# A change to a kernel

A Trainium2 kernel in raw Bass. Each change is traced through the code before it is run; then its result is given, and at the end why.

## The inputs

From the reference program:

~~~python
D_MODEL = 1024
BATCH = 1
SEQ = 2048
DEPTH = 1
D_MIX = D_MODEL
D_MLSTM = D_MIX // 2
D_CONV = D_MIX - D_MLSTM
N_MLSTM_HEADS = 4
HEAD_DIM = D_MLSTM // N_MLSTM_HEADS
CONV_WIDTH = 3
CHUNK = 128
N_EXPERTS = 16
N_GROUPS = 4
EXPERTS_PER_GROUP = N_EXPERTS // N_GROUPS
TOP_K = 2
D_FF_EXPERT = D_MODEL // 2
EXPERT_BLOCK = 128
LN_EPS = 1e-5
ALPHA = (2 * DEPTH) ** 0.25
BETA = (8 * DEPTH) ** -0.25
OFF_Q = 0
OFF_K = OFF_Q + D_MLSTM
OFF_V = OFF_K + D_MLSTM
OFF_O = OFF_V + D_MLSTM
OFF_I = OFF_O + D_MLSTM
OFF_F = OFF_I + N_MLSTM_HEADS
OFF_B = OFF_F + N_MLSTM_HEADS
OFF_C = OFF_B + D_CONV
OFF_X = OFF_C + D_CONV
P_IN = OFF_X + D_CONV
kernel_name = "hybrid_mlstm_shortconv_grouped_moe_deepnorm"
_drawn_inputs = setup_inputs
def setup_inputs(seed: int = 0) -> dict:
    key = jax.random.key(seed)
    ks = jax.random.split(key, 16)
    f32 = jnp.float32
    x = jax.random.normal(ks[0], (BATCH, SEQ, D_MODEL), f32)
    col_scale = jnp.ones((P_IN,), f32).at[OFF_V:OFF_O].set(BETA).at[OFF_X:P_IN].set(BETA)
    w_in = jax.random.normal(ks[1], (DEPTH, D_MODEL, P_IN), f32) * (D_MODEL ** -0.5) * col_scale
    b_in = (0.02 * jax.random.normal(ks[2], (DEPTH, P_IN), f32)).at[:, OFF_F:OFF_B].add(
        jnp.linspace(3.0, 6.0, N_MLSTM_HEADS, dtype=f32))
    conv_w = jax.random.normal(ks[3], (DEPTH, CONV_WIDTH, D_CONV), f32) * (CONV_WIDTH ** -0.5)
    mh_norm_g = 1.0 + 0.02 * jax.random.normal(ks[4], (DEPTH, D_MLSTM), f32)
    w_out = jax.random.normal(ks[5], (DEPTH, D_MIX, D_MODEL), f32) * (D_MIX ** -0.5) * BETA
    ln_mix_g = 1.0 + 0.02 * jax.random.normal(ks[6], (DEPTH, D_MODEL), f32)
    ln_mix_b = 0.02 * jax.random.normal(ks[7], (DEPTH, D_MODEL), f32)
    router_w = jax.random.normal(ks[8], (D_MODEL, N_EXPERTS), f32) * (D_MODEL ** -0.5)
    router_b = 0.01 * jax.random.normal(ks[9], (N_EXPERTS,), f32)
    w_gate = jax.random.normal(ks[10], (DEPTH, N_EXPERTS, D_MODEL, D_FF_EXPERT), f32) * (D_MODEL ** -0.5)
    w_up = jax.random.normal(ks[11], (DEPTH, N_EXPERTS, D_MODEL, D_FF_EXPERT), f32) * (D_MODEL ** -0.5)
    w_down = jax.random.normal(ks[12], (DEPTH, N_EXPERTS, D_FF_EXPERT, D_MODEL), f32) * (D_FF_EXPERT ** -0.5) * BETA
    ln_moe_g = 1.0 + 0.02 * jax.random.normal(ks[13], (DEPTH, D_MODEL), f32)
    ln_moe_b = 0.02 * jax.random.normal(ks[14], (DEPTH, D_MODEL), f32)
    return {"x": x, "w_in": w_in, "b_in": b_in, "conv_w": conv_w, "mh_norm_g": mh_norm_g, "w_out": w_out,
            "ln_mix_g": ln_mix_g, "ln_mix_b": ln_mix_b, "router_w": router_w, "router_b": router_b,
            "w_gate": w_gate, "w_up": w_up, "w_down": w_down, "ln_moe_g": ln_moe_g, "ln_moe_b": ln_moe_b}
def setup_inputs(seed=0):
    import zlib
    import numpy as np
    out = dict(_drawn_inputs(seed))
    spreads = {}
    factors = {'mh_norm_g': 3.752, 'ln_moe_g': 2.744, 'ln_moe_b': 2.873}
    for name, (base, spread) in spreads.items():
        noise = np.random.default_rng([zlib.crc32(name.encode()), seed]).standard_normal(out[name].shape)
        drawn = base * np.exp(spread * noise) if base else spread * noise
        out[name] = __import__('jax').numpy.asarray(drawn.astype(out[name].dtype))
    for name, factor in factors.items():
        out[name] = (out[name] * factor).astype(out[name].dtype)
    return out
~~~

## The kernel

This version passes the check below. Parts that the changes do not touch are left out, as marked.

~~~python
import concourse.bass as bass
from concourse import mybir
from contextlib import ExitStack
P = 128
F32 = mybir.dt.float32
F32R = mybir.dt.float32r
BF16 = mybir.dt.bfloat16
I32 = mybir.dt.int32
ALU = mybir.AluOpType
ACT = mybir.ActivationFunctionType
AX_ = mybir.AxisListType
LN_EPS = 1e-5
# ... lines 13 to 18 left out
COLS = 3
LIST_TILES = (5, 5, 5, 3)
# ... lines 21 to 30 left out
def wait_apart(engine, carrier, sem, value):
    engine.wait_ge(sem, value)
    engine.sem_inc(carrier, 1)
class Kept:
    pass
class Order:
    def __init__(self, engine, sem, per_turn, before=0):
        self.engine, self.sem, self.per_turn, self.before, self.n = engine, sem, per_turn, before, 0
    def step(self, instruction):
        self.n += 1
        instruction.then_inc(self.sem, 1)
    def due(self, turn=0):
        return self.sem, turn * self.per_turn + self.before + self.n
    def wait(self, turn=0):
        self.engine.wait_ge(*self.due(turn))
# ... lines 46 to 48 left out
RT = 4
# ... lines 50 to 54 left out
    v.lg, v.masked, v.first, v.second, v.key, v.prod = (b[:, k * n:(k + 1) * n] for k in range(6))
# ... lines 56 to 60 left out
    v.x1_ready = keep.x1_ready
# ... lines 62 to 71 left out
def routing_constants(pool, keep, ii, own_sem, S):
    own = Order(pool, own_sem, 0)
# ... lines 74 to 95 left out
        own.step(pool.affine_select(out=keep.fold[:], in_=keep.fold[:], compare_op=ALU.not_equal, fill=1.0,
                                    base=-TW * k, pattern=[[-1, N_EXPERTS]], channel_multiplier=1))
    own.step(pool.affine_select(out=keep.before, in_=keep.ones, compare_op=ALU.is_gt, fill=0.0, base=0,
                                pattern=[[1, P]], channel_multiplier=-1))
    own.wait()
def turn_rows(pe, keep, v, n, t, rows):
    pe.wait_ge(v.x1_ready, n * RT + t + 1)
# ... lines 103 to 109 left out
def turned_rows(engine, v, n, t, half):
# ... lines 111 to 113 left out
    engine.activation(dst, src, ACT.Copy).then_inc(v.taken[half], 1)
# ... lines 115 to 124 left out
def logits_taken(act, keep, v, n):
    act.wait_ge(v.logits_ps, n + 1)
    act.activation(v.partial, v.logits[:], ACT.Identity, bias=keep.router_b[:, 0:1]).then_inc(v.partial_done, 1)
# ... lines 128 to 133 left out
def exponentials(act, v, n):
    act.wait_ge(v.centred, n + 1)
    act.activation(v.lg, v.lg, ACT.Exp).then_inc(v.expd, 1)
# ... lines 137 to 152 left out
def centred_logits(dve, keep, v, own, turn, n):
# ... lines 154 to 158 left out
    dve.tensor_tensor(by_token(v.lg), raw, spread(mx, RT, N_EXPERTS), ALU.subtract).then_inc(v.centred, 1)
def choices(dve, keep, v, own, turn, n):
# ... lines 161 to 191 left out
    for top, oh in ((t1, v.first), (t2, v.second)):
# ... lines 193 to 199 left out
    dve.tensor_tensor(v.both[:], v.first, v.second, ALU.add).then_inc(v.chosen, 1)
    own.step(dve.tensor_tensor(v.last_class[:], v.first.rearrange("p (t e) -> p t e", t=RT)[:, :, NE - 1],
# ... lines 202 to 206 left out
    for k, oh in enumerate((v.first, v.second)):
# ... lines 208 to 210 left out
def ranks(dve, keep, v, own, turn, n):
# ... lines 212 to 219 left out
    for k, oh in enumerate((v.first, v.second)):
        do(dve.tensor_tensor(v.prod, oh, v.rank[:], ALU.mult))
        do(dve.tensor_reduce(v.pair_rank[:, k * RT:(k + 1) * RT], by_token(v.prod), AX_.X, ALU.add))
    dve.sem_inc(v.ranked, 1)
# ... lines 224 to 229 left out
def mixer(nc, keep, x, w_in, b_in, conv_w, mh_g, w_out, ln_g, ln_b, router_w, router_b, x1_dram, acc_dram, rows_dram,
          n_groups, alpha):
    S, D = x.shape
# ... lines 233 to 236 left out
    GT = BANK
    NG = S // GT
    NT = GT // P
    KC = D // P
# ... lines 241 to 250 left out
    NB = 9
    ST = 2 * NB
# ... lines 253 to 257 left out
    SLOT = {}
    for c in range(NT):
        for k in range(3):
            n = 3 * c + k
            SLOT[(8 + n // 2, 2 * (n % 2))] = ("S1", "S2", "S3")[k], c
    LAST_Y = 14
    SLOT[(LAST_Y, 0)] = "Y", NT - 1
    for t in range(NT):
        SLOT[(15 + t // 2, 2 * (t % 2))] = "X", t
# ... lines 267 to 277 left out
    with ctx:
# ... lines 279 to 292 left out
        CUR = keep.conv_or_residual
        CT = CUR[:, 0:NT * GT].rearrange("p (t n) -> p t n", t=NT)
        U = CUR[:, NT * GT:].rearrange("p (t n) -> p t n", t=NT)
        R = CUR[:, 0:NT * D].rearrange("p (t n) -> p t n", t=NT)
        lnb = keep.ln_bias
# ... lines 298 to 300 left out
        IG, FF, BR, CM = (sb(n, [NH, GT]) for n in ("row_i", "row_f", "row_b", "row_max"))
# ... lines 302 to 305 left out
        NAT = sb("columns", [P, NT, 4, NH])
# ... lines 307 to 316 left out
        lstat = sb("ln_stats", [P, NT, 2, 6])
        lmv = sb("ln_mean_var", [P, NT, 2])
        lrs = sb("ln_rstd", [P, NT])
# ... lines 320 to 324 left out
        eps = sb("eps", [P, 1])
# ... lines 326 to 328 left out
        lng = sb("ln_gain", [P, D])
# ... lines 330 to 359 left out
        x_in = [sem(f"x_rows_in{k}") for k in range(2)]
        xt_ps = sem("xT_in_psum")
# ... lines 362 to 377 left out
        dt_done = sem("decay_matrix_ready")
# ... lines 379 to 394 left out
        lvar_done = sem("ln_var_ready")
        ln_gained = sem("ln_gain_applied")
        ln_done = sem("ln_normalised")
        x1_out, xa_out = sem("x1_stored"), sem("alpha_x1_stored")
        dve_own = sem("dve_own")
        act_own = sem("act_own")
        pool_own = sem("pool_own")
        pool_idle = sem("pool_wait_carrier")
        dve_idle = sem("dve_wait_carrier")
# ... lines 404 to 413 left out
        def _(sp):
            def load_stage(g, stage, after):
                n = g * ST + stage + after * ST
                if after or stage:
                    sp.wait_ge(split_l, n - 1)
                sp.dma_start(raw[:, stage % 2], w_view(stage)).then_inc(raw_in[stage % 2], 16)
            for t in range(NT):
                sp.dma_start(R[:, t], x[t * P:(t + 1) * P]).then_inc(first_x[t], 16)
            sp.dma_start(wgr[:], w_in[:, OFF_I:OFF_B].rearrange("(c p) n -> p c n", p=P)).then_inc(gates_w_in, 16)
            load_stage(0, 0, 0)
# ... lines 424 to 430 left out
            for dst, row in ((bv, b_in[2 * DM:3 * DM]), (bo, b_in[3 * DM:4 * DM]), (lng, ln_g), (lnb, ln_b)):
                sp.dma_start(dst[:], row.partition_broadcast(P)).then_inc(consts_in, 16)
            sp.wait_ge(router_zero, 1)
# ... lines 434 to 440 stand in the diff
                        sp.wait_ge(exps_in, g + 1)
                        sp.dma_start(rows_dram[0:NH], IG[:]).then_inc(max_out, 16)
                    if stage == 5:
                        sp.wait_ge(zero_out, 4 * 16)
                        sp.sem_inc(sp_idle, 1)
# ... lines 446 to 449 left out
                        sp.dma_start(rows_dram[NH:NH + 1, 0:NH * NT].rearrange("a (h c) -> (a h) c", h=NH), SPR[:])\
                          .then_inc(decay_out, 16)
                    if stage == 6:
# ... lines 453 to 459 stand in the diff
            own = Order(pool, pool_own, POOL_TURN)
            pool.memset(ident[:], 0.0).then_inc(consts_made, 1)
            pool.memset(mask[:], 0.0).then_inc(consts_made, 1)
# ... lines 463 to 467 left out
            routing_constants(pool, keep, XN[:, 0, 0:P].bitcast(I32), stay_own, S)
            pool.memset(XN[:, 0], 0.0).then_inc(stay_made, 1)
            pool.wait_ge(stay_made, 1)
# ... lines 471 to 477 stand in the diff
                wait_apart(pool, pool_idle, max_in, (g + 1) * 16)
                pool.wait_ge(consts_made, 4)
# ... lines 480 to 496 stand in the diff
                    wait_apart(pool, pool_idle, v.x1_ready, g * NT + t + 1)
                    row = g * GT + t * P
                    pool.dma_start(x1_dram[bass.ds(row, P)], R[:, t]).then_inc(x1_out, 16)
                wait_apart(pool, pool_idle, x1_out, (g + 1) * NT * 16)
                for t in range(NT):
                    wait_apart(pool, pool_idle, v.turned, g * NT + t + 1)
                    own.step(pool.tensor_scalar(R[:, t], R[:, t], alpha, None, ALU.mult))
# ... lines 504 to 514 stand in the diff
            def split_stage(g, stage, after):
                n = g * ST + stage + after * ST
                use = g * NB + stage // 2 + after * NB
                act.wait_ge(raw_in[stage % 2], (use + 1) * 16)
                if stage % 2:
                    act.wait_ge(acc_full, g * FULL + stage // 2 * NT + after * FULL)
                else:
                    act.wait_ge(stage_used, use)
                act.activation(wh[:, stage % 2], raw[:, stage % 2], ACT.Copy).then_inc(split_h, 1)
            def take(g, stage, tiles):
                b = stage // 2
                if b not in BY_ACT or stage % 2 == 0:
                    if b == BB and stage % 2:
                        for t in tiles:
                            act.wait_ge(dve_out, g * N_DVE + dve_count(BB) * NT + t + 1)
                            act.activation(yTh[:, NH + t], YC[t % 2], ACT.Copy).then_inc(ych_done, 1)
                    return
                for t in tiles:
                    act.wait_ge(acc_full, g * FULL + b * NT + t + 1)
                    if b == QB:
                        act.activation(qT[:, t], acc[t][:], ACT.Identity, bias=bq[:, t:t + 1]).then_inc(act_out, 1)
                    else:
                        if t == 0:
                            act.wait_ge(xa_out, g * NT * 16)
                        act.activation(CT[:, t], acc[t][:], ACT.Identity, bias=bc_[:, t:t + 1]).then_inc(act_out, 1)
            def xt_tile(g, t, after):
                act.wait_ge(xt_ps, g * NT + t + 1 + after * NT)
                for k in range(2):
                    ins = act.activation(xTh[:, 4 * k:4 * k + 4, t * P:(t + 1) * P],
                                         aux[2 * (t % 2) + k][:].rearrange("p (c n) -> p c n", c=4), ACT.Copy)
                ins.then_inc(xt_h, 1)
            def sigmoid_o(g, t):
                act.wait_ge(dve_out, g * N_DVE + dve_count(OB) * NT + t + 1)
                own.step(act.activation(OG[:, t], OG[:, t], ACT.Exp, scale=-1.0))
                own.wait(g)
                own.step(act.activation(OG[:, t], OG[:, t], ACT.Ln, bias=1.0))
                own.wait(g)
                act.activation(OG[:, t], OG[:, t], ACT.Exp, scale=-1.0).then_inc(o_gate, 1)
            def extra(g, what, c, routed):
                if what == "S1":
                    if c == 0:
                        act.wait_ge(masked, (g + 1) * NH)
                        if routed:
                            act.wait_ge(v.ranked, g)
                    act.wait_ge(s1_ps, g * NT + c + 1)
                    for h in range(NH):
                        ins = act.activation(DT[:, h], MB[:, h, c], ACT.Exp,
                                             bias=NAT[:, c, 3, h:h + 1])
                    ins.then_inc(dt_done, 1)
                if what == "Y" or (what == "S1" and c > 0):
# ... lines 565 to 567 left out
                    for h in range(NH):
                        ins = act.activation(yTh[:, h, cy * P:(cy + 1) * P], a[:, h * P:(h + 1) * P],
                                             ACT.Copy, scale=mhg[:, h:h + 1])
                    ins.then_inc(yh_done, 1)
                if what == "S2":
                    act.wait_ge(num_ps, g * NT + c + 1)
                    act.wait_ge(y_ps, g * NT + c)
                    for h in range(NH):
                        o = (h % 2) * W
                        ins = act.activation(NU[:, h], aux[2 + h // 2][:, o:o + W], ACT.Copy,
                                             scale=NAT[:, c, 0, h:h + 1])
                    ins.then_inc(inter_done, 1)
                    act.wait_ge(var_done, g * NT + c + 1)
                    own.step(act.activation(rstd[:], mv[:, :, 1], ACT.Ln, bias=eps[:, 0:1]))
                    own.wait(g)
                    act.activation(rstd[:], rstd[:], ACT.Exp, scale=-0.5).then_inc(rs_done, 1)
# ... lines 584 to 591 left out
            act.activation(gate_run[0], wgr[:, :, 0:NH], ACT.Copy)
            act.activation(gate_run[1], wgr[:, :, NH:], ACT.Copy).then_inc(gates_w_split, 1)
            for t in range(NT // 2, NT):
                xt_tile(0, t, 0)
# ... lines 596 to 606 stand in the diff
                        own.wait(g)
                        act.activation(CM[:], CM[:], ACT.Ln, bias=1.0).then_inc(f_log, 1)
                    if stage == 3:
                        act.wait_ge(exps_in, g + 1)
                        act.activation(ROWS[0:NH], ROWS[0:NH], ACT.Exp)
                        act.activation(ROWS[32:32 + NH], ROWS[32:32 + NH], ACT.Exp, scale=-1.0)
                        act.activation(ROWS[64:64 + NH], ROWS[64:64 + NH], ACT.Exp)
# ... lines 614 to 627 stand in the diff
                        for t in range(2 * stage - 2, 2 * stage):
                            for half in range(2):
                                turned_rows(act, v, g - 1, t, half)
                    if routed and stage == 3:
# ... lines 632 to 637 stand in the diff
                own.step(act.activation(lrs[:], lrs[:], ACT.Exp, scale=-0.5))
                own.wait(g)
# ... lines 640 to 650 stand in the diff
            def split_stage(g, stage, after):
                n = g * ST + stage + after * ST
                dve.wait_ge(split_h, n + 1)
                dve.tensor_tensor(wl[:, stage % 2], raw[:, stage % 2], wh[:, stage % 2].bitcast(F32),
                                  ALU.subtract).then_inc(split_l, 1)
            def take(g, stage, tiles):
                b = stage // 2
                if stage % 2 == 0 or b in BY_ACT:
                    return
                for t in tiles:
                    dve.wait_ge(acc_full, g * FULL + b * NT + t + 1)
                    a = acc[t][:]
                    ah = acc[t][:].rearrange("p (h n) -> p h n", h=NH)
                    if b == KB:
                        dve.tensor_scalar(kT[:, t], a, bk[:, t:t + 1], DH ** -0.5, ALU.add, ALU.mult)\
                           .then_inc(dve_out, 1)
                    elif b == VB:
                        dve.tensor_tensor(V[:, t, :, 0:DH], ah, bv[:].rearrange("p (h n) -> p h n", h=NH),
                                          ALU.add).then_inc(dve_out, 1)
                    elif b == OB:
                        dve.tensor_tensor(OG[:, t], a, bo[:], ALU.add).then_inc(dve_out, 1)
                    elif b == XB:
                        dve.scalar_tensor_tensor(out=U[:, t, 2:], in0=a, scalar=bx[:, t:t + 1], in1=CT[:, t],
                                                 op0=ALU.add, op1=ALU.mult).then_inc(dve_out, 1)
                    elif b == BB:
                        if t > 1:
                            dve.wait_ge(conv_done, g * NT + t - 1)
                        dve.scalar_tensor_tensor(out=YC[t % 2], in0=a, scalar=bb[:, t:t + 1], in1=CT[:, t],
                                                 op0=ALU.add, op1=ALU.mult).then_inc(dve_out, 1)
                        if t:
                            y_conv_low(g, t - 1)
                        if t == NT - 1:
                            y_conv_low(g, t)
                    else:
                        n0 = (b - OUT0) * BANK
                        if b == OUT0:
                            dve.wait_ge(res_in[t], (g + 1) * 16)
                        dve.scalar_tensor_tensor(out=R[:, t, n0:n0 + BANK], in0=R[:, t, n0:n0 + BANK], scalar=alpha,
                                                 in1=a, op0=ALU.mult, op1=ALU.add).then_inc(dve_out, 1)
                if stage >= 2 * OUT0 + 1:
                    k = b - OUT0
                    dve.wait_ge(dve_out, g * N_DVE + dve_count(b) * NT + tiles.stop)
                    for t in tiles:
                        ins = dve.bn_stats(lstat[:, t, k], R[:, t, k * BANK:(k + 1) * BANK])
                    own.step(ins)
# ... lines 696 to 706 left out
            def y_conv_low(g, t):
                dve.wait_ge(ych_done, g * NT + t + 1)
                dve.tensor_tensor(yTl[:, NH + t], YC[t % 2], yTh[:, NH + t].bitcast(F32), ALU.subtract)\
                   .then_inc(conv_done, 1)
            def xt_tile(g, t, after):
                dve.wait_ge(xt_h, g * NT + t + 1 + after * NT)
                for k in range(2):
                    sl = (slice(None), slice(4 * k, 4 * k + 4), slice(t * P, (t + 1) * P))
                    ins = dve.tensor_tensor(xTl[sl], aux[2 * (t % 2) + k][:].rearrange("p (c n) -> p c n", c=4),
                                            xTh[sl].bitcast(F32), ALU.subtract)
                ins.then_inc(xt_done, 1)
            def extra(g, what, c):
                if what == "S1":
# ... lines 720 to 722 left out
                    dve.wait_ge(dt_done, g * NT + c + 1)
                    dve.tensor_tensor(DT[:], DT[:], aux[1][:].rearrange("p (h n) -> p h n", h=NH),
                                      ALU.mult).then_inc(pt_done, 1)
                if what == "Y" or (what == "S1" and c > 0):
# ... lines 727 to 729 left out
                    for h in range(NH):
                        sl = (slice(None), h, slice(cy * P, (cy + 1) * P))
                        ins = dve.scalar_tensor_tensor(out=yTl[sl], in0=a[:, h * P:(h + 1) * P],
                                                       scalar=mhg[:, h:h + 1], in1=yTh[sl].bitcast(F32),
                                                       op0=ALU.mult, op1=ALU.subtract)
                    ins.then_inc(yl_done, 1)
                if what == "S2":
# ... lines 737 to 755 left out
                    wait_apart(dve, dve_idle, *own.due(g))
                    for h in range(NH):
                        ins = dve.bn_aggr(mv[:, h], stat[:, h])
                    ins.then_inc(var_done, 1)
                    dve.wait_ge(rs_done, g * NT + c + 1)
                    for h in range(NH):
                        ins = dve.tensor_scalar(NU[:, h, 0:DH], NU[:, h, 0:DH], mv[:, h, 0:1], rstd[:, h:h + 1],
                                                ALU.subtract, ALU.mult)
# ... lines 764 to 784 left out
            dve.memset(eps[:], LN_EPS)
# ... lines 786 to 793 left out
            dve.tensor_tensor(gate_run[2], wgr[:, :, 0:NH], gate_run[0].bitcast(F32), ALU.subtract)
            dve.tensor_tensor(gate_run[3], wgr[:, :, NH:], gate_run[1].bitcast(F32), ALU.subtract)\
               .then_inc(gates_w_split, 1)
            for t in range(NT // 2, NT):
                xt_tile(0, t, 0)
# ... lines 799 to 809 stand in the diff
                        own.step(dve.tensor_scalar(CM[:], aux[0][96:96 + NH], bf[:, 0:1], None, ALU.add))
                        own.step(dve.tensor_scalar(FF[:], aux[0][32:32 + NH], 1.0, None, ALU.mult))
                        own.wait(g)
# ... lines 813 to 817 left out
                    if stage == 1:
                        dve.wait_ge(f_log, g + 1)
                        own.step(dve.scalar_tensor_tensor(out=FF[:], in0=FF[:], scalar=0.0, in1=CM[:], op0=ALU.min,
                                                          op1=ALU.subtract))
                        own.wait(g)
                        for c in range(NT):
                            s = slice(c * P, (c + 1) * P)
# ... lines 825 to 827 left out
                        own.step(dve.tensor_tensor(BR[:], IG[:], FF[:], ALU.subtract))
                        own.wait(g)
                        for c in range(NT):
                            s = slice(c * P, (c + 1) * P)
# ... lines 832 to 834 left out
                    if stage == 2:
                        own.wait(g)
                        last = FF[:].rearrange("h (c n) -> h c n", c=NT)[:, :, P - 1]
                        bmax = CM[:].rearrange("h (c n) -> h c n", c=NT)[:, :, P - 1]
                        dve.wait_ge(exps_in, g)
                        own.step(dve.tensor_tensor_scan(MS[:, 1:], bmax, last, MS[:, 0:1], ALU.max, ALU.add))
# ... lines 841 to 844 left out
                        own.step(dve.tensor_tensor(GM[:], last, MS[:, 1:], ALU.subtract))
                        own.wait(g)
                        dve.tensor_tensor(ROWS[0:NH].rearrange("h (c n) -> h c n", c=NT), before, cm3, ALU.subtract)
# ... lines 848 to 859 left out
                    if routed and stage == 4:
                        centred_logits(dve, keep, v, own, g, g - 1)
                        choices(dve, keep, v, own, g, g - 1)
                    if routed and stage == 6:
                        ranks(dve, keep, v, own, g, g - 1)
                        kept_of(dve, keep, v, g - 1)
                    early = range(NT - 1)
                    if stage == Y_CONV:
# ... lines 868 to 881 stand in the diff
                            taps(g, t)
                    take(g, stage, range(early.stop, NT))
                wait_apart(dve, dve_idle, *own.due(g))
                for t in range(NT):
                    ins = dve.bn_aggr(lmv[:, t], lstat[:, t])
                ins.then_inc(lvar_done, 1)
                dve.wait_ge(lvar_done, g + 1)
# ... lines 889 to 900 stand in the diff
                pe.matmul(out, ah, bh, start=first, stop=False)
                pe.matmul(out, ah, bl, start=False, stop=False)
                return pe.matmul(out, al, bh, start=False, stop=last)
            def tile(g, stage, t):
# ... lines 905 to 913 left out
                for k in range(KH):
                    kc = half * KH + k
                    first, last = kc == 0, kc == KC - 1
                    cols = slice(t * P, (t + 1) * P)
                    if b in BY_CHANNEL:
                        ins = three(acc[t][:], wh[:, s, k, cols], wl[:, s, k, cols], sh[:, kc], sl[:, kc], first, last)
                    else:
                        ins = three(acc[t][:], sh[:, kc, cols], sl[:, kc, cols], wh[:, s, k], wl[:, s, k], first, last)
# ... lines 922 to 925 left out
            def xt_tile(g, t, after):
                n = g * NT + t + after * NT
                if after:
                    rows = XN[:, t % 2]
                    pe.wait_ge(x_in[t % 2], (g * (NT // 2) + t // 2 + 1) * 16)
# ... lines 931 to 934 left out
                else:
                    rows = R[:, t]
# ... lines 937 to 942 left out
                ins.then_inc(xt_ps, 1)
            def extra(g, what, c):
                cols = slice(c * P, (c + 1) * P)
# ... lines 946 to 984 left out
            pe.wait_ge(consts_made, 3)
            for t in range(NT):
# ... lines 987 to 993 stand in the diff
                    pe.matmul(aux[0][:], wg[:, cols], xTh[:, k], start=(k == 0), stop=False)
                    ins = pe.matmul(aux[0][:], wg[:, cols], xTl[:, k], start=False, stop=(k == KC - 1))
                ins.then_inc(gates_ps, 1)
                for stage in range(ST):
                    pe.wait_ge(split_l, g * ST + stage + 1)
                    if stage == 5:
                        pe.wait_ge(rows_done, g + 1)
                        for c in range(NT):
                            ins = pe.transpose(aux[3][:, c * P:(c + 1) * P], ROWS[:, c * P:(c + 1) * P], ident[:])
                        ins.then_inc(nat_ps, 1)
                    if stage == LAST_Y + 1:
                        pe.wait_ge(conv_done, (g + 1) * NT)
                    if stage == LAST_Y:
                        pe.wait_ge(yl_done, g * NT + NT - 1)
                    for t in range(NT):
# ... lines 1009 to 1015 stand in the diff
                            if what == "turn":
                                if k == 1:
                                    pe.wait_ge(f_neg, g + 1)
                                turn_rows(pe, keep, v, g - 1, k, R[:, k])
                            elif what == "logits":
                                pe.wait_ge(router_in, 32)
                                logits(pe, keep, v, g - 1)
                            elif what == "fold":
                                fold_logits(pe, keep, v, g - 1)
# ... lines 1025 to 1033 stand in the diff
    KC = D // P
    NG = S // (RT * P)
    ROUNDS = keep.most_rounds
    R = keep.conv_or_residual[:, 0:RT * D].rearrange("p (t n) -> p t n", t=RT)
    ctx = ExitStack()
    with ctx:
# ... lines 1040 to 1062 left out
        n = NG - 1
# ... lines 1064 to 1068 left out
        before = NG - 1
        x1_out, ax_out, ax_done = keep.late_x1, keep.late_acc, sem("alpha_x1_ready")
        made = sem("iotas_made")
        own_sem = sem("dve_own")
# ... lines 1073 to 1075 left out
        def _(sp):
            load_gate_up(sp, keep, w_gate[0], w_up[0])
            load_down(sp, keep, w_down[0])
            for t in range(RT):
                sp.wait_ge(v.x1_ready, before * RT + t + 1)
                row = S - (RT - t) * P
                sp.dma_start(x1_dram[row:row + P], R[:, t]).then_inc(x1_out, 16)
        @block.gpsimd
        def _(pool):
            own = Order(pool, pool_sem, 0)
# ... lines 1086 to 1092 left out
            pool.sem_inc(made, 1)
        @block.scalar
        def _(act):
# ... lines 1096 to 1099 left out
            for t in range(RT):
                act.wait_ge(v.x1_ready, before * RT + t + 1)
                act.activation(AX[:, t], R[:, t], ACT.Copy, scale=alpha).then_inc(ax_done, 1)
                act.wait_ge(ax_done, t + 1)
                row = S - (RT - t) * P
                act.dma_start(acc_dram[row:row + P], AX[:, t]).then_inc(ax_out, 16)
        @block.tensor
        def _(pe):
            for t in range(RT):
                turn_rows(pe, keep, v, before, t, R[:, t])
# ... lines 1110 to 1113 left out
        def _(dve):
            own = Order(dve, own_sem, 0)
# ... lines 1116 to 1118 left out
            def row(t):
                dve.tensor_tensor(R[:, t], R[:, t], keep.ln_bias[:], ALU.add).then_inc(v.x1_ready, 1)
            def take(t):
# ... lines 1122 to 1132 stand in the diff
            own.step(dve.tensor_scalar(keep.quarter[:], quarter[:, 0:1], -4.0, None, ALU.add))
            own.step(dve.tensor_scalar(quarter[:, 1:2], quarter[:, 0:1], -1.0, float(3 * S + 3 + 8 * P), ALU.mult, ALU.add))
            own.step(dve.tensor_copy(keep.repeat[:].rearrange("p (j i) -> p j i", j=P // UT),
# ... lines 1136 to 1148 left out
            own.step(dve.tensor_tensor(fits[:, 1:2], group_most[:, n_groups - 1:], count[:, NE - 1:], ALU.subtract))
# ... lines 1150 to 1166 left out
def load_gate_up(engine, keep, w_gate, w_up):
    half = keep.raw_gu.shape[2] // 2
    for k, w in enumerate((w_gate, w_up)):
        src = w.rearrange("(c p) n -> p c n", p=P)
        for q in range(2):
            c = slice(q * half, (q + 1) * half)
            engine.dma_start(keep.raw_gu[:, k, c], src[:, c]).then_inc(keep.gu_in, 16)
def load_down(engine, keep, w_down):
    src = w_down.rearrange("(c p) n -> p c n", p=P)
    half = keep.raw_dn.shape[1] // 2
    for q in range(2):
        c = slice(q * half, (q + 1) * half)
        engine.dma_start(keep.raw_dn[:, c], src[:, c]).then_inc(keep.dn_in, 16)
def experts(nc, keep, x1_dram, acc_dram, w_gate, w_up, w_down, ln_g, ln_b, out):
    S, D = out.shape
    NE, _, F = w_gate.shape
    KC = D // P
# ... lines 1184 to 1190 left out
    A, B, U = range(COLS)
    AT = (slice(0, P), slice(P, 2 * P), slice(2 * P, CAP))
    ROWS = (P, P, UT)
    LAST = NE - 1
    GROUPS = len(LIST_TILES)
    PG = NE // GROUPS
    NLIST = sum(LIST_TILES)
# ... lines 1198 to 1201 left out
    RTILES = 3
# ... lines 1203 to 1210 left out
    with ctx:
# ... lines 1212 to 1230 left out
        last = done[:, 0:2 * NE].rearrange("p (a e) -> p a e", a=2)
# ... lines 1232 to 1245 left out
        eps = sb("eps", [P, 1])
# ... lines 1247 to 1252 left out
        lng, lnb = free[:, RTILES * D:(RTILES + 1) * D], keep.ln_bias
        spare = raw_gu[:].rearrange("p k c n -> p (k c n)").rearrange("p (t d) -> p t d", d=D)
        R = [free[:, t * D:(t + 1) * D] for t in range(RTILES)] + [spare[:, COLS + t] for t in range(LIST_TILES[-1])]
# ... lines 1256 to 1260 left out
        py = [ps(f"y_psum{k}", [P, BANK]) for k in range(2)]
# ... lines 1262 to 1273 left out
        x_in = [sem(f"x_rows_in{k}") for k in range(COLS)]
# ... lines 1275 to 1289 left out
        act_own = sem("act_own")
        ended, idle = sem("round_ended"), sem("wait_carrier")
        dve_own = sem("dve_own")
# ... lines 1293 to 1295 left out
        def all_ended(engine, r):
            engine.sem_inc(ended, 1)
# ... lines 1298 to 1300 left out
        def _(sp):
            n_rounds = trips(sp)
            with sp.Fori(0, n_rounds) as r:
# ... lines 1304 to 1309 left out
                sp.dma_start(lnb[:], ln_b.partition_broadcast(P)).then_inc(ln_in, 16)
                wait_apart(sp, idle, s_ps, r + 1)
                sp.dma_start(lng, ln_g.partition_broadcast(P)).then_inc(ln_in, 16)
# ... lines 1313 to 1323 left out
                sp.sem_inc(idle, 1)
        @block.gpsimd
        def _(pool):
            def gather(r, e, k):
                n = ROWS[k]
                pool.indirect_dma_start(out=X[0:n, k], out_offset=None, in_=x1_dram,
                                        in_offset=bass.IndirectOffsetOnAxis(
                                            ap=gather_i[0:n, COLS * e + k:COLS * e + k + 1], axis=0))\
                    .then_inc(x_in[k], 16)
# ... lines 1333 to 1350 left out
            def list_rows(r, e):
                if e not in BATCH:
                    return
                for i in BATCH[e]:
                    pool.indirect_dma_start(out=R[row_tile(i)], out_offset=None, in_=acc_dram,
                                            in_offset=bass.IndirectOffsetOnAxis(ap=list_i[:, i:i + 1], axis=0))\
                        .then_inc(rows_in, 16)
            def list_store(r, e):
                if e not in BATCH:
                    return
                for n, i in enumerate(BATCH[e]):
                    wait_apart(pool, idle, normed, r * NLIST + listed_before(e) + n + 1)
                    pool.indirect_dma_start(out=out, out_offset=bass.IndirectOffsetOnAxis(ap=list_i[:, i:i + 1], axis=0),
                                            in_=R[row_tile(i)], in_offset=None, bounds_check=S - 1, oob_is_err=False)\
# ... lines 1365 to 1380 left out
            with pool.Fori(0, n_rounds) as r:
# ... lines 1382 to 1425 left out
        def _(act):
            def split_gu(r, n):
# ... lines 1428 to 1433 left out
                act.activation(wh[:, n % RING].rearrange("p c k n -> p k c n"),
                               raw_gu[:, :, :, f * P:(f + 1) * P], ACT.Copy).then_inc(gu_h, 1)
            def split_dn(r, e):
# ... lines 1437 to 1441 left out
                for v in range(2):
                    act.activation(dh[:, 2 * v:2 * v + 2], raw_dn[:, 2 * v:2 * v + 2], ACT.Copy).then_inc(dn_h, 1)
            def x_high(r, e, k, part):
# ... lines 1445 to 1450 left out
                act.activation(xTh[:, part * n:(part + 1) * n, AT[k]],
                               xT_at[k][part][:, 0:n * ROWS[k]].rearrange("p (c n) -> p c n", c=n), ACT.Copy)\
# ... lines 1453 to 1459 left out
            def h_high(r, e, f):
# ... lines 1461 to 1463 left out
                act.activation(hTh[:, f], hT[:, f], ACT.Copy).then_inc(hh_done, 1)
            def y_half(r, e, k):
# ... lines 1466 to 1470 left out
                act.activation(Y[:, k, 0:BANK], py[0][:], ACT.Copy,
                               scale=gate[:, COLS * e + k:COLS * e + k + 1]).then_inc(y_act, 1)
            def y_quarters(r, e):
# ... lines 1474 to 1478 left out
                act.activation(YU[:], px[1][:, 0:DQ], ACT.Copy, scale=last[:, 1, e:e + 1]).then_inc(yu_done, 1)
# ... lines 1480 to 1484 left out
            def row_rstd(r, e):
# ... lines 1486 to 1491 left out
                act.activation(rstd[:, 0:n], rstd[:, 0:n], ACT.Exp, scale=-0.5).then_inc(rs_done, 1)
            def end_rstd_of(r, n, k):
# ... lines 1494 to 1498 left out
                act.activation(end_rstd[:, k:k + 1], end_rstd[:, k:k + 1], ACT.Exp, scale=-0.5).then_inc(end_rs, 1)
# ... lines 1500 to 1541 left out
        def _(dve):
            DVE_TURN = 104 + NE * FC
            own = Order(dve, dve_own, DVE_TURN)
            def split_gu(r, n):
# ... lines 1546 to 1549 left out
                dve.tensor_tensor(wl[:, n % RING].rearrange("p c k n -> p k c n"),
                                  raw_gu[:, :, :, f * P:(f + 1) * P],
                                  wh[:, n % RING].rearrange("p c k n -> p k c n").bitcast(F32),
                                  ALU.subtract).then_inc(gu_l, 1)
            def split_dn(r, e):
                for v in range(2):
                    dve.wait_ge(dn_h, r * (NE * 2) + 2 * e + v + 1)
                    s = slice(2 * v, 2 * v + 2)
                    dve.tensor_tensor(dl[:, s], raw_dn[:, s], dh[:, s].bitcast(F32), ALU.subtract).then_inc(dn_l, 1)
            def x_low(r, e, k, part):
# ... lines 1560 to 1564 left out
                dve.tensor_tensor(xTl[sl], xT_at[k][part][:, 0:n * ROWS[k]].rearrange("p (c n) -> p c n", c=n),
                                  xTh[sl].bitcast(F32), ALU.subtract).then_inc(xl_done, 1)
# ... lines 1567 to 1571 left out
            def h_low(r, e, f):
                dve.wait_ge(hh_done, r * (NE * FC) + e * FC + f + 1)
                dve.tensor_tensor(hTl[:, f], hT[:, f], hTh[:, f].bitcast(F32), ALU.subtract).then_inc(hl_done, 1)
# ... lines 1575 to 1614 left out
            def tables(r):
# ... lines 1616 to 1642 left out
                dve.tensor_copy(last_i[:], last[:, 0]).then_inc(scatter_ready, 1)
# ... lines 1644 to 1654 left out
            def list_one_hots(r, part):
# ... lines 1656 to 1667 left out
                if part == 2:
# ... lines 1669 to 1674 left out
                    dve.sem_inc(list_oh, 1)
# ... lines 1676 to 1712 left out
            def lists(r):
                row, none = small2[:, 0:NLIST], small2[:, 64:64 + NLIST]
# ... lines 1715 to 1724 left out
                dve.tensor_copy(list_i[:], row).then_inc(lists_done, 1)
            def row_stats(r, e):
# ... lines 1727 to 1733 left out
                wait_apart(dve, idle, *own.due(r))
# ... lines 1735 to 1750 left out
            def end_add(r, k, q):
# ... lines 1752 to 1755 left out
                scale = last[:, 1, LAST:] if k == U else gate[:, c:c + 1]
                own.step(dve.scalar_tensor_tensor(out=part, in0=from_ps, scalar=scale, in1=part,
                                                  op0=ALU.mult, op1=ALU.add))
                wait_apart(dve, idle, *own.due(r))
                own.step(dve.bn_stats(end_stats[:, k, q], part))
            def end_sums(r, k):
# ... lines 1762 to 1769 left out
                wait_apart(dve, idle, *own.due(r))
# ... lines 1771 to 1787 left out
            def end_norm(r, n, k):
                if k == U:
                    dve.wait_ge(quarters_in, r * (2 * QUARTERS * 16) + 2 * QUARTERS * 16)
                gain, bias = (lng_q, lnb_q) if k == U else (lng, lnb[:])
# ... lines 1792 to 1797 left out
            dve.memset(eps[:], LN_EPS).then_inc(eps_made, 1)
# ... lines 1799 to 1857 left out
        def _(pe):
# ... lines 1859 to 1862 left out
            def turn_x(r, e, k):
                if e == NE:
                    return
                wait_apart(pe, idle, x_in[k], r * (NE * 16) + (e + 1) * 16)
# ... lines 1867 to 1970 left out
def hybrid_layer(nc, x, w_in, b_in, conv_w, mh_g, w_out, ln_mix_g, ln_mix_b, router_w, router_b,
                 w_gate, w_up, w_down, ln_moe_g, ln_moe_b, out, alpha, n_groups):
    S, D = x.shape
# ... lines 1974 to 1978 left out
    with ctx:
# ... lines 1980 to 2002 left out
        keep.before, keep.ones = (keep.places[:, k * P // 2:(k + 1) * P // 2].bitcast(BF16) for k in range(2))
# ... lines 2004 to 2006 left out
        keep.x1_ready, keep.turned = sem("x1_ready"), sem("x1T_in_psum")
# ... lines 2008 to 2050 left out
~~~

## The check

Each version is built for the chip and then run in the instruction-level simulator with its race detector on. The run must end, and the outputs must be finite and agree with the reference within bounds. A version can fail by a data race, a semaphore race, a deadlock, NaN or inf, wrong values, a read of memory that it has not written, or a refusal by the build. The simulator fills memory that was never written with NaN and refuses most reads of bytes that still belong to an earlier tile. The race detector takes semaphore waits and drains, with what follows from them, as order. Queue order serves between TensorE's matmuls and transposes, except in the row-tile case below; on another engine it does not order a compute instruction's write after an earlier compute instruction's read, whatever the distance. It also counts as data races, when nothing orders them, two engines on one PSUM bank and 32-partition quadrant, reads included; two matmuls from different row tiles of one tiling mode into one bank and quadrant; and two Pool instructions in which different Q7 cores both read or both write the same 16 partitions, the cores being counted from each operand's start partition. A wait on an engine's compute instruction covers its earlier compute instructions. Most reads of SBUF or PSUM bytes last written under another tensor's name are refused, padding included.

## Change 1, to the kernel above

~~~diff
--- before.py
+++ after.py
@@ -434,7 +434,7 @@
             sp.dma_start(keep.router_w[:, :, 0:N_EXPERTS], router_w.rearrange("(c p) n -> p c n", p=P))\
               .then_inc(router_in, 16)
             sp.dma_start(keep.router_b[0:N_EXPERTS], router_b.rearrange("(e a) -> e a", a=1)).then_inc(router_in, 16)
-            with sp.Fori(0, NG) as g:
+            def group(g, last):
                 for stage in range(1, ST):
                     load_stage(g, stage, 0)
                     if stage == 4:
@@ -453,7 +453,11 @@
                         sp.wait_ge(decay_out, (g + 1) * 16)
                         sp.dma_start(SPB[:].rearrange("p h c -> p (h c)"),
                                      rows_dram[NH, 0:NH * NT].partition_broadcast(P)).then_inc(decay_in, 16)
-                load_stage(g, 0, 1)
+                if not last:
+                    load_stage(g, 0, 1)
+            with sp.Fori(0, NG - 1) as g:
+                group(g, False)
+            group(NG - 1, True)
         POOL_TURN = NT
         @block.gpsimd
         def _(pool):
@@ -471,7 +475,7 @@
             for k in range(4):
                 pool.dma_start(acc_dram[S + k * P:S + (k + 1) * P], XN[:, 0]).then_inc(zero_out, 16)
             pool.wait_ge(consts_in, N_CONSTS)
-            def loads(g):
+            def loads(g, last):
                 def load_next(t):
                     row = (g + 1) % NG * GT + t * P
                     pool.dma_start(XN[:, t % 2], x[bass.ds(row, P)]).then_inc(x_in[t % 2], 16)
@@ -480,17 +484,19 @@
                 for h in range(NH):
                     pool.tensor_tensor(MB[:, h], MB[:, h], mask[:].unsqueeze(1).to_broadcast([P, NT, P]), ALU.add)\
                         .then_inc(masked, 1)
-                wait_apart(pool, pool_idle, dt_done, (g + 1) * NT)
-                for t in range(2):
-                    load_next(t)
+                if not last:
+                    wait_apart(pool, pool_idle, dt_done, (g + 1) * NT)
+                    for t in range(2):
+                        load_next(t)
                 wait_apart(pool, pool_idle, conv_done, (g + 1) * NT)
                 for t in range(NT):
                     pool.dma_start(R[:, t], x[bass.ds(g * GT + t * P, P)]).then_inc(res_in[t], 16)
-                for t in range(2, NT):
-                    wait_apart(pool, pool_idle, xt_ps, g * NT + NT + t - 1)
-                    load_next(t)
+                if not last:
+                    for t in range(2, NT):
+                        wait_apart(pool, pool_idle, xt_ps, g * NT + NT + t - 1)
+                        load_next(t)
             with pool.Fori(0, NG - 1) as g:
-                loads(g)
+                loads(g, False)
                 for t in range(NT):
                     pool.wait_ge(ln_done, g * NT + t + 1)
                     pool.tensor_tensor(R[:, t], R[:, t], lnb[:], ALU.add).then_inc(v.x1_ready, 1)
@@ -504,11 +510,15 @@
                     wait_apart(pool, pool_idle, *own.due(g))
                     pool.dma_start(acc_dram[bass.ds(g * GT + t * P, P)], R[:, t]).then_inc(xa_out, 16)
             assert own.n == POOL_TURN
-            loads(NG - 1)
+            loads(NG - 1, True)
             for stored in (x1_out, xa_out):
                 pool.wait_ge(stored, (NG - 1) * NT * 16)
-            for k in range(2):
-                pool.wait_ge(x_in[k], NG * NT // 2 * 16)
+                pool.sem_inc(pool_idle, 1)
+            for t in range(NT - 1):
+                pool.wait_ge(ln_done, (NG - 1) * NT + t + 1)
+                pool.tensor_tensor(R[:, t], R[:, t], lnb[:], ALU.add).then_inc(v.x1_ready, 1)
+            pool.wait_ge(v.x1_ready, NG * NT - 1)
+            pool.sem_inc(pool_idle, 1)
         @block.scalar
         def _(act):
             own = Order(act, act_own, 0)
@@ -596,11 +606,12 @@
             split_stage(0, 0, 0)
             act.wait_ge(dve_consts, 1)
             act.wait_ge(consts_in, N_CONSTS)
-            def group(g, routed):
+            def group(g, routed, last):
                 for stage in range(ST):
                     if stage == LAST_Y:
                         extra(g, "Y", NT - 1, routed)
-                    split_stage(g, (stage + 1) % ST, (stage + 1) // ST)
+                    if not last or stage + 1 < ST:
+                        split_stage(g, (stage + 1) % ST, (stage + 1) // ST)
                     if stage == 0:
                         act.wait_ge(f_neg, g + 1)
                         own.step(act.activation(CM[:], CM[:], ACT.Exp))
@@ -614,14 +625,14 @@
                         act.activation(SPR[:], SPR[:], ACT.Exp).then_inc(rows_done, 1)
                     if stage in SIGMOID_STAGE[1:]:
                         sigmoid_o(g, SIGMOID_STAGE.index(stage))
-                    if (stage, 0) in SLOT and stage != LAST_Y:
+                    if (stage, 0) in SLOT and stage != LAST_Y and not (last and stage > LAST_Y):
                         extra(g, *SLOT[(stage, 0)], routed)
                     if stage == SIGMOID_STAGE[0]:
                         sigmoid_o(g, 0)
                     early = 0 if stage == Y_CONV else NT - 1
                     take(g, stage, range(early))
                     for t in range(1, NT):
-                        if (stage, t) in SLOT and stage != LAST_Y:
+                        if (stage, t) in SLOT and stage != LAST_Y and not (last and stage > LAST_Y):
                             extra(g, *SLOT[(stage, t)], routed)
                     take(g, stage, range(early, NT))
                     if routed and stage in (1, 2):
@@ -632,6 +643,17 @@
                         logits_taken(act, keep, v, g - 1)
                     if routed and stage == 4:
                         exponentials(act, v, g - 1)
+                if last:
+                    for t in range(NT):
+                        one = slice(t, t + 1)
+                        act.wait_ge(lvar_done, g + t + 1)
+                        own.step(act.activation(lrs[:, one], lmv[:, one, 1], ACT.Ln, bias=eps[:, 0:1]))
+                        own.wait(g)
+                        own.step(act.activation(lrs[:, one], lrs[:, one], ACT.Exp, scale=-0.5))
+                        own.wait(g)
+                        act.wait_ge(ln_gained, g * NT + t + 1)
+                        act.activation(R[:, t], R[:, t], ACT.Copy, scale=lrs[:, one]).then_inc(ln_done, 1)
+                    return
                 act.wait_ge(lvar_done, g + 1)
                 own.step(act.activation(lrs[:], lmv[:, :, 1], ACT.Ln, bias=eps[:, 0:1]))
                 own.wait(g)
@@ -640,11 +662,13 @@
                 for t in range(NT):
                     act.wait_ge(ln_gained, g * NT + t + 1)
                     act.activation(R[:, t], R[:, t], ACT.Copy, scale=lrs[:, t:t + 1]).then_inc(ln_done, 1)
-            group(0, False)
+            group(0, False, False)
             own = Order(act, act_own, own.n, 0)
-            with act.Fori(1, NG) as g:
-                group(g, True)
+            with act.Fori(1, NG - 1) as g:
+                group(g, True, False)
             assert own.n == own.per_turn, own.n
+            own = Order(act, act_own, 0, (NG - 1) * own.n)
+            group(NG - 1, True, True)
         @block.vector
         def _(dve):
             own = Order(dve, dve_own, 0)
@@ -799,11 +823,21 @@
             split_stage(0, 0, 0)
             dve.wait_ge(dve_consts, 1)
             dve.wait_ge(consts_in, N_CONSTS)
-            def group(g, routed):
+            def group(g, routed, final):
                 for stage in range(ST):
                     if stage == LAST_Y:
                         extra(g, "Y", NT - 1)
-                    split_stage(g, (stage + 1) % ST, (stage + 1) // ST)
+                    if not final or stage + 1 < ST:
+                        split_stage(g, (stage + 1) % ST, (stage + 1) // ST)
+                    if final and stage + 1 == ST:
+                        for t in range(NT):
+                            take(g, stage, range(t, t + 1))
+                            wait_apart(dve, dve_idle, *own.due(g))
+                            dve.bn_aggr(lmv[:, t], lstat[:, t]).then_inc(lvar_done, 1)
+                            dve.wait_ge(lvar_done, g + t + 1)
+                            dve.scalar_tensor_tensor(out=R[:, t], in0=R[:, t], scalar=lmv[:, t, 0:1], in1=lng[:],
+                                                     op0=ALU.subtract, op1=ALU.mult).then_inc(ln_gained, 1)
+                        return
                     if stage == 0:
                         dve.wait_ge(gates_ps, g + 1)
                         own.step(dve.tensor_scalar(BR[:], aux[0][64:64 + NH], bi[:, 0:1], None, ALU.add))
@@ -868,14 +902,14 @@
                         dve.wait_ge(num_ps, g * NT + NT)
                         take(g, stage, range(1))
                         early = range(1, 1)
-                    if (stage, 0) in SLOT and stage != LAST_Y:
+                    if (stage, 0) in SLOT and stage != LAST_Y and not (final and stage > LAST_Y):
                         extra(g, *SLOT[(stage, 0)])
                     if stage == Y_CONV - 1:
                         for t in range(NT // 2):
                             taps(g, t)
                     take(g, stage, early)
                     for t in range(1, NT):
-                        if (stage, t) in SLOT and stage != LAST_Y:
+                        if (stage, t) in SLOT and stage != LAST_Y and not (final and stage > LAST_Y):
                             extra(g, *SLOT[(stage, t)])
                     if stage == Y_CONV - 1:
                         for t in range(NT // 2, NT):
@@ -889,12 +923,14 @@
                 for t in range(NT):
                     dve.scalar_tensor_tensor(out=R[:, t], in0=R[:, t], scalar=lmv[:, t, 0:1], in1=lng[:],
                                              op0=ALU.subtract, op1=ALU.mult).then_inc(ln_gained, 1)
-            group(0, False)
+            group(0, False, False)
             first = own.n
             own = Order(dve, dve_own, first + ROUTED_STEPS, -ROUTED_STEPS)
-            with dve.Fori(1, NG) as g:
-                group(g, True)
+            with dve.Fori(1, NG - 1) as g:
+                group(g, True, False)
             assert own.n == own.per_turn, (first, own.n)
+            own = Order(dve, dve_own, 0, first + (NG - 2) * own.n)
+            group(NG - 1, True, True)
         @block.tensor
         def _(pe):
             def three(out, ah, al, bh, bl, first, last):
@@ -987,7 +1023,7 @@
                 xt_tile(0, t, 0)
             pe.wait_ge(dve_consts, 1)
             pe.wait_ge(gates_w_split, 3)
-            def group(g, routed):
+            def group(g, routed, last):
                 pe.wait_ge(xt_done, g * NT + NT)
                 for k in range(KC):
                     cols = slice(k * NH, k * NH + P)
@@ -1009,7 +1045,7 @@
                         if stage == LAST_Y and t == NT - 1:
                             pe.wait_ge(yl_done, g * NT + NT)
                         tile(g, stage, t)
-                        if (stage, t) in SLOT:
+                        if (stage, t) in SLOT and not (last and stage > LAST_Y):
                             extra(g, *SLOT[(stage, t)])
                         if routed and (stage, t) in ROUTE:
                             what, k = ROUTE[(stage, t)]
@@ -1025,9 +1061,10 @@
                             else:
                                 counts(pe, keep, v, g - 1)
             pe.wait_ge(stay_made, 1)
-            group(0, False)
-            with pe.Fori(1, NG) as g:
-                group(g, True)
+            group(0, False, False)
+            with pe.Fori(1, NG - 1) as g:
+                group(g, True, False)
+            group(NG - 1, True, True)
 def route(nc, keep, x1_dram, acc_dram, w_gate, w_up, w_down, n_groups, alpha):
     S, D = x1_dram.shape
     NE = N_EXPERTS
@@ -1122,11 +1159,9 @@
                 dve.wait_ge(v.turned, before * RT + t + 1)
                 dve.tensor_copy(v.x1T[t][:, 4:8], v.banks[t % 2][1][:].rearrange("p (c n) -> p c n", c=4))\
                    .then_inc(v.taken[1], 1)
-            row(0)
-            for t in range(1, RT):
-                row(t)
-                take(t - 1)
-            take(RT - 1)
+            row(RT - 1)
+            for t in range(RT):
+                take(t)
             do(dve.tensor_scalar(quarter_i[:], keep.dump[:], float(-S - 1), None, ALU.add))
             do(dve.tensor_scalar(quarter_i[:], quarter_i[:], 5, None, ALU.arith_shift_right))
             do(dve.tensor_copy(quarter[:, 0:1], quarter_i[:]))
~~~

### Trace

1. Hunks in order.
- SP: the body becomes `group(g, last)`. Groups 0..2 run in a `Fori`, group 3 is unrolled, and the last one skips `load_stage(g, 0, 1)` (raw, raw_in).
- Pool `loads(g, last)`: the last call drops the `dt_done` wait, four XN loads and two `xt_ps` waits.
- Pool tail: the `x_in` waits go. Bias adds on R[:,0..2] with `x1_ready` increments arrive, with a closing wait.
- ACT: the last group skips the stage-0 split and the X slots, and computes lrs per tile. Its Order is rebuilt.
- DVE: the last group skips the same work, and stage 17 runs take, bn_aggr and gain per tile. Its Order is rebuilt.
- PE: the last group skips the X slots.
- Route DVE: only `row(RT - 1)` remains, then four takes.

2. Constants: S=2048 and GT=BANK=512 give NG=4, NT=4, ST=18. X slots lie at (15,0), (15,2), (16,0), (16,2). S slots end at stage 8+11//2=13 and Y is at 14. So `stage > LAST_Y` removes exactly the four X slots on PE, ACT and DVE.

3. Weight pipeline: is any split missing for PE? PE waits `split_l` at g*18+stage+1, at most 3*18+18=72. Splits made are 1 initially, 18 in each of groups 0..2, and 17 in the last, so 1+54+17=72. SP loads stages 0..17 of group 3: stage 0 by group 2's trailing load, 1..17 by `group(NG - 1, True)`. Every raw load has an ACT wait on `raw_in`, so none is left in flight, and none is waited for that is not issued.

4. x pipeline: each loop trip issues two loads on each `x_in`. Trips 0..2 give 96. The last PE X tile (g=2, t=2 or 3) waits (2*2+1+1)*16=96. Group 3's gates wait `xt_done` at 3*4+4=16: 4 initial tiles plus 12 from groups 0..2, which is 16. No XN DMA is outstanding, so losing the final `x_in` waits loses nothing.

5. Does the removed `dt_done` wait leave the R loads exposed? They still wait `conv_done` at 16, which DVE reaches only while taking the BB block and its conv halves. DVE had already waited `dt_done` at each S1 slot, the last of them c=3 (n=9) at stage 12. The CT and U readers are DVE's own work behind conv_done. Older DMA reads of R are behind ACT's `xa_out` wait at g*NT*16=192 before it rewrites CT. The x1 stores were waited for in the loop.

6. ACT Order. Group 0 gives N steps, and the loop uses per_turn N. After groups 0, 1 and 2 the semaphore is 3N. The new object has per_turn 0 and before `(NG - 1) * own.n`, evaluated with the old own.n=N, so 3N. `own.wait(g)` with g=3 therefore gives 3N+n, which is correct.

7. DVE Order. Group 0 makes `first`. Trips g=1 and 2 each make own.n = first+ROUTED_STEPS. The loop's due at g=1 is first+n. The new base is first+2*own.n, the value after group 2. It matches.

8. DVE stage 17, t=0: `take(g, 17, range(0, 1))` waits acc_full for tile 0, writes the second half of R[:,0], waits dve_out with `tiles.stop`=1, runs bn_stats into lstat[:,0,1], and steps. The wait on own.due covers that step and, as a wait covers earlier instructions, the stage-15 stats of half 0. bn_aggr makes `lvar_done` 4 (groups 0..2 gave 3), and DVE waits g+t+1=4. At t=3 it reaches 7 and the wait is 7. The gain reads R[:,t], whose two halves are finished by dve_out waits, and lmv[:,t]. The early return skips the rest of stage 17: X work is none, and the printed routed work ends at stage 6. Stage conditions in left-out lines cannot be read.

9. lmv and lstat reuse: could DVE overwrite lmv[:,0] while ACT still reads group 2's? DVE waited `res_in` at 64 in group 3. Pool issued those loads after `ln_done` 12, and ACT's group-2 lrs reads precede that. lstat reads of group 2 are behind `lvar_done` 3. Within group 3, DVE writes column t+1 while ACT reads column t, which are disjoint bytes.

10. ACT tail: for t it waits lvar_done 3+t+1, then Ln over lmv[:, one, 1] into lrs[:, one], both [P,1]. An own wait follows, then Exp, another own wait, `ln_gained` 12+t+1, and the scale with a [P,1] operand. Group 2's reads of lrs come before the `xa_out` 192 wait met in group 3. Ln and Exp are the functions already used, on SBUF only.

11. Pool tail: could it wait for ever? `ln_done` 13, 14, 15 come from ACT, which needs only DVE, which needs acc_full from PE. PE's outputs need nothing from these pool adds. Pool's add on R[:,t] follows ACT's write of R[:,t]. DVE meanwhile touches R[:,t+1] or later. All operands are SBUF, so GpSimd may take them. lnb is behind `consts_in`.

12. Handoff of `x1_ready`: pool makes 12 in the loop, then 13..15, and waits for 15 before leaving the block. Route's DVE makes 16 for row 3. Is DVE's increment ordered after pool's? They stand in different blocks, and pool's own completion wait with a following `sem_inc(pool_idle, 1)` precedes its exit. Route's printed row code reads ACT's ln output with no printed ln_done wait, so the block edge appears to order engines. Its lines are not printed. Even for a reader that looks only at counts, 13..15 belong to pool's in-order adds on R[:,0..2] and 16 to R[:,3].

13. Route consumers: PE, SP and ACT wait before*RT+t+1 = 13..16, matching those producers. DVE issues `row(3)` before any take, so PE's fourth turn cannot be starved. Takes run in t order, matching the alternate banks. Removed rows 0..2 carried no other wait, and no row is added twice: pool 0..2, DVE 3.

14. PE: skipping X leaves aux and xTh untouched. Stages 15..17 use acc and the y tiles behind `conv_done` and `yl_done`. Stage 17's DVE read of acc[t] waits for its own tile count and sits in a separate bank from PE's next tile.

15. Weighing: counts close for split_l, x_in, xt_done, lvar_done, both Orders and x1_ready. The riskiest new access is pool's in-place add on R[:,t] handed to route's engines. It is closed by `pool.wait_ge(ln_done, (NG - 1) * NT + t + 1)` before and `pool.wait_ge(v.x1_ready, NG * NT - 1)` after. The remaining doubt lies in left-out stage conditions and the block edge. The forecast is a pass.

Verdict before the run: it passes the check (chance of passing: 85 in 100).

### Result

The version passed the check. It also gave the right result on a Trainium2 chip.

## Why change 1 passed

A near version deadlocked:

~~~text
DeadlockException: Deadlock detected!
simulate(): machine quiescent with 47 timeline(s) still parked — deadlock:
  core 0 I-1725: parked on SemWait { wait: SyncWait { sync_type: semaphore, id: 133, ant_name: Some("mix_acc_full"), wait_mode: sem_ge_imm, wait_value: Some(33), wait_reg: None }, receive_overhead_ns: 7 }
  core 0 I-371: parked on SemWait { wait: SyncWait { sync_type: semaphore, id: 175, ant_name: Some("mix_ln_normalised"), wait_mode: sem_ge_reg, wait_value: None, wait_reg: Some("Pool_tmp_368") }, receive_overhead_ns: 35 }
[cut]
~~~

From that version to this one:

~~~diff
--- before.py
+++ after.py
@@ -824,11 +824,11 @@
             dve.wait_ge(dve_consts, 1)
             dve.wait_ge(consts_in, N_CONSTS)
-            def group(g, routed, last):
+            def group(g, routed, final):
                 for stage in range(ST):
                     if stage == LAST_Y:
                         extra(g, "Y", NT - 1)
-                    if not last or stage + 1 < ST:
+                    if not final or stage + 1 < ST:
                         split_stage(g, (stage + 1) % ST, (stage + 1) // ST)
-                    if last and stage + 1 == ST:
+                    if final and stage + 1 == ST:
                         for t in range(NT):
                             take(g, stage, range(t, t + 1))
@@ -903,5 +903,5 @@
                         take(g, stage, range(1))
                         early = range(1, 1)
-                    if (stage, 0) in SLOT and stage != LAST_Y and not (last and stage > LAST_Y):
+                    if (stage, 0) in SLOT and stage != LAST_Y and not (final and stage > LAST_Y):
                         extra(g, *SLOT[(stage, 0)])
                     if stage == Y_CONV - 1:
@@ -910,5 +910,5 @@
                     take(g, stage, early)
                     for t in range(1, NT):
-                        if (stage, t) in SLOT and stage != LAST_Y and not (last and stage > LAST_Y):
+                        if (stage, t) in SLOT and stage != LAST_Y and not (final and stage > LAST_Y):
                             extra(g, *SLOT[(stage, t)])
                     if stage == Y_CONV - 1:
~~~

The easiest place to break is a Python name. In DVE's `group`, stage 2 of the body assigns `last = FF[:].rearrange("h (c n) -> h c n", c=NT)[:, :, P - 1]`. The flag is called `final`, so `if final and stage + 1 == ST` and the guards on `split_stage` and `extra` still read the argument. The deciding rule is Python's, seen in the code: a parameter assigned in the body loses its argument.

In the near version the parameter was `last`. From stage 2 of group 0 it held an access pattern, evidently truthy. DVE then skipped the X slots at stages 15 and 16, took the per-tile ending and returned, leaving out the next group's split, though PE and ACT still acted as in a non-final group.

The message fits. `mix_acc_full` at 33 is 0*36 + 8*4 + 0 + 1: group 0, block 8, tile 0, most likely DVE's stage-17 `take`. PE likely stopped earlier in an X slot, waiting for DVE to finish with `aux`; that wait is left out. Pool is parked on `mix_ln_normalised`, which depends on DVE's gains. The differing lines are only the renames. PE's and ACT's printed `group` bodies do not rebind `last`.

The trace in hindsight. The count checks, mainly steps 3, 4, 6, 7, 8 and 13, carried the pass: 72 splits, 96 on `x_in`, bases 3N and first+2*own.n, and 13..16 on `x1_ready` all recount. None, however, tested whether the new flag survives the DVE body; step 8 took `final` for granted, though the stage-2 assignment to `last` was printed. Step 5 assumed where the BB block falls, step 12 inferred the block edge, and step 14 took bank separation from unprinted shapes. The pass settles the doubts about stage conditions and the block edge in the simulator, and the right chip result agrees.

To carry over. When a change adds a flag parameter to a long Python body that emits instructions, search the whole body for an assignment to that name before each later test of it, separately for every engine's copy.
